# A change to a kernel

A Trainium2 kernel in raw Bass. Each change is traced through the code before it is run; then its result is given, and at the end why.

## The inputs

From the reference program:

~~~python
D_MODEL = 1024
BATCH = 1
SEQ = 256
DEPTH = 2
HEAD_DIM = 64
D_MIX = D_MODEL
A_WIDTH = D_MIX // 4
A_GROUPS = A_WIDTH // HEAD_DIM
CHUNK = 128
B_WIDTH = D_MIX // 2
B_HEADS = B_WIDTH // HEAD_DIM
DILATED_PATTERNS = ((128, 1), (512, 4), (2048, 16))
C_WIDTH = D_MIX - A_WIDTH - B_WIDTH
C_HEADS = C_WIDTH // HEAD_DIM
RET_CHUNK = 128
ROPE_BASE = 10000.0
IN_COLS = 2 * A_WIDTH + 3 * B_WIDTH + 4 * C_WIDTH
N_GROUPS = 4
EXPERTS_PER_GROUP = 4
N_EXPERTS = N_GROUPS * EXPERTS_PER_GROUP
TOP_K_INNER = 2
EXPERT_HIDDEN = D_MODEL // 2
EPS = 1e-6
kernel_name = 'hybrid_gmlp_dilated_retention_hmoe'
_drawn_inputs = setup_inputs
def setup_inputs(seed: int = 0) -> dict:
    key = jax.random.key(seed)
    ks = jax.random.split(key, 20)
    L, D = DEPTH, D_MODEL
    def nrm(k, shape, scale):
        return scale * jax.random.normal(k, shape, jnp.float32)
    return {
        'x': nrm(ks[0], (BATCH, SEQ, D), 1.0),
        'norm1': 1.0 + nrm(ks[1], (L, D), 0.05),
        'w_in': nrm(ks[2], (L, D, IN_COLS), D ** -0.5),
        'a_ln_g': 1.0 + nrm(ks[3], (L, A_WIDTH), 0.05),
        'a_ln_b': nrm(ks[4], (L, A_WIDTH), 0.02),
        'a_ws': nrm(ks[5], (L, A_GROUPS, CHUNK, CHUNK), CHUNK ** -0.5),
        'a_bs': 1.0 + nrm(ks[6], (L, A_GROUPS, CHUNK), 0.1),
        'ret_gn': 1.0 + nrm(ks[7], (L, C_WIDTH), 0.05),
        'w_out': nrm(ks[8], (L, D_MIX, D), D_MIX ** -0.5),
        'norm2': 1.0 + nrm(ks[9], (L, D), 0.05),
        'router_g': nrm(ks[10], (L, D, N_GROUPS), D ** -0.5),
        'router_gb': nrm(ks[11], (L, N_GROUPS), 0.01),
        'router_e': nrm(ks[12], (L, D, N_EXPERTS), D ** -0.5),
        'router_eb': nrm(ks[13], (L, N_EXPERTS), 0.01),
        'w_gate': nrm(ks[14], (L, N_EXPERTS, D, EXPERT_HIDDEN), D ** -0.5),
        'w_up': nrm(ks[15], (L, N_EXPERTS, D, EXPERT_HIDDEN), D ** -0.5),
        'w_down': nrm(ks[16], (L, N_EXPERTS, EXPERT_HIDDEN, D), EXPERT_HIDDEN ** -0.5),
        'final_norm': 1.0 + nrm(ks[17], (D,), 0.05),
    }
def setup_inputs(seed=0):
    import zlib
    import numpy as np
    out = dict(_drawn_inputs(seed))
    spreads = {}
    factors = {'a_ln_b': 4.402, 'router_gb': 2.902}
    for name, (base, spread) in spreads.items():
        noise = np.random.default_rng([zlib.crc32(name.encode()), seed]).standard_normal(out[name].shape)
        drawn = base * np.exp(spread * noise) if base else spread * noise
        out[name] = jnp.asarray(drawn.astype(out[name].dtype))
    for name, factor in factors.items():
        out[name] = (out[name] * factor).astype(out[name].dtype)
    return out
~~~

## The kernel

This version passes the check below. Parts that the changes do not touch are left out, as marked.

~~~python
import numpy as np
import concourse.bass as bass
from concourse import mybir
from contextlib import ExitStack
F32 = mybir.dt.float32
I32 = mybir.dt.int32
ALU = mybir.AluOpType
ACT = mybir.ActivationFunctionType
AX = mybir.AxisListType
P = 128
D = 1024
SEQ = 256
DEPTH = 2
T = SEQ // P
DC = D // P
HD = 64
# ... lines 17 to 19 left out
A_W, B_W, C_W = D // 4, D // 2, D // 4
GROUPS, PER_GROUP = 4, 4
EXPERTS = GROUPS * PER_GROUP
PAIRS = EXPERTS // 2
SLOTS = P // 2
ROUTE = GROUPS + EXPERTS
# ... lines 26 to 38 stand in the diff
        a, b = CONST_AT[name]
        c[:, a:b] = v.reshape(P, b - a)
    i = np.arange(P)
    put("ident", np.eye(P))
    def logc(t, s):
# ... lines 44 to 59 left out
        else:
            sw[m - half, m] = 1.0
# ... lines 62 to 68 stand in the diff
class Signal:
    def __init__(self, sem, turn, start=0):
        self.sem, self.turn, self.start = sem, turn, start
    def at(self, i, k):
        return i * self.turn + (k + self.start)
def hybrid_trunk(nc, x_in, norm1, w_in, a_ln_g, a_ln_b, a_ws, a_bs, ret_gn, w_out, norm2, router_g, router_gb,
                 router_e, router_eb, w_gate, w_up, w_down, final_norm, table, out):
    ctx = ExitStack()
    with ctx:
# ... lines 78 to 80 left out
        def signal(name, turn, start=0):
            return Signal(ctx.enter_context(nc.semaphore(name)), turn, start)
# ... lines 83 to 91 left out
        hT = sb("hT", [P, DC, SEQ])
        const = sb("const", [P, CONST_COLS])
        za = sb("za", [P, T, 2 * A_W])
        at = 0
# ... lines 96 to 106 left out
        work0 = sb("work0", [P, D])
        work1 = sb("work1", [P, D])
        work2 = sb("work2", [P, C_W * T])
# ... lines 110 to 116 left out
        gain1 = sb("gain1", [P, DC])
        gain2 = sb("gain2", [P, DC])
        rw = sb("rw", [P, DC, ROUTE])
        rb = sb("rb", [P, ROUTE])
        sumsq = sb("sumsq", [P, T])
        meansq = sb("meansq", [P, 8])
        rstd = sb("rstd", [P, 8])
        newton = sb("newton", [P, 8])
# ... lines 125 to 131 left out
        gsum = sb("gsum", [P, 8])
# ... lines 133 to 138 left out
        fullest = sb("fullest", [P, 1])
        more = sb("more", [P, 3])
        more_sum = sb("more_sum", [P, 1])
        last_f = sb("last_f", [P, 1])
        items = sb("items", [P, 2], I32)
        xT = sb("xT", [P, 2, DC, P])
# ... lines 145 to 150 stand in the diff
        psum = ctx.enter_context(nc.psum_tensor("psum", [P, 8, 512], F32))
# ... lines 152 to 168 stand in the diff
        probs_turned = signal("probs_turned", 2)
        probs_copied_a, probs_copied_d = signal("probs_copied_a", 2), signal("probs_copied_d", 2)
# ... lines 171 to 178 left out
        spatial_done = signal("spatial_done", 1)
        mix_ready = signal("mix_ready", 1)
# ... lines 181 to 191 stand in the diff
        up_loaded = [signal(f"up_loaded{b}", 16) for b in range(2)]
        down_loaded = [signal(f"down_loaded{b}", 32) for b in range(2)]
        gated, upped, gate_exp = signal("gated", 2, 4), signal("upped", 2, 4), signal("gate_exp", 1)
# ... lines 195 to 204 stand in the diff
        gate_d = w_gate.rearrange("l (q e) (p c) n -> (l q) p e c n", e=2, c=DC)
        up_d = w_up.rearrange("l (q e) (p c) n -> (l q) p e c n", e=2, c=DC)
        down_d = w_down.rearrange("l (q e) (p c) n -> (l q) p e c n", e=2, c=HC)
        BQ, BK, ZA, CQK, CVG, BV = range(6)
        PIECE_BANK = (0, 2, 0, 2, 0, 0)
# ... lines 210 to 214 left out
        def _(sp):
            sp.dma_start(x[:], x_in.rearrange("b (t p) d -> p (b t) d", p=P)).then_inc(x_loaded.sem, 16)
            sp.wait_ge(range_zeroed.sem, 1)
            with sp.Fori(0, DEPTH) as l:
                first = sp.value_load(items[0:1, 1:2], min_val=0, max_val=4 * PAIRS * DEPTH)
                def load_piece(j, src):
                    s = j % 2
                    if j < 2:
                        sp.wait_ge(downed.sem, downed.at(first, 0))
# ... lines 224 to 250 left out
                sp.wait_ge(attended.sem, attended.at(l, 2))
                settle(sp)
                load_halves(gate_w[1], gate_d, gate_loaded[1], None, None, l * PAIRS + 1)
                sp.wait_ge(out_done.sem, out_done.at(l, 2 * T))
                settle(sp)
                load_halves(down_w, down_d, down_loaded, None, None, l * PAIRS)
                sp.wait_ge(items_ready.sem, items_ready.at(l, 1))
                settle(sp)
                last = sp.value_load(items[0:1, 1:2], min_val=PAIRS, max_val=4 * PAIRS * DEPTH)
                def pair(g):
                    return sp.snap((g & (PAIRS - 1)) + l * PAIRS)
                with sp.Fori(first, last - 2, 2) as g0:
                    for o in range(2):
                        g = g0 + o
                        load_halves(gate_w[o], gate_d, gate_loaded[o], gated, g, pair(g + 2))
                        load_halves(up_w, up_d, up_loaded, upped, g, pair(g + 1))
# ... lines 267 to 275 stand in the diff
                row = lambda a: a[bass.ds(l, 1), :]
                pool.dma_start(gain1[:], norm1[bass.ds(l, 1)].rearrange("l (p c) -> (l p) c", c=DC)).then_inc(gain1_loaded.sem, 16)
                pool.dma_start(ws[:], a_ws[bass.ds(l, 1)].rearrange("l g t s -> (l t) g s")).then_inc(ws_loaded.sem, 16)
                for dst, src in [
# ... lines 280 to 283 left out
                    pool.dma_start(dst, src).then_inc(mix_params_loaded.sem, 16)
            load_mix_params(0)
            with pool.Fori(0, DEPTH) as l:
                step = [0]
                def link(ins):
# ... lines 289 to 295 stand in the diff
                        (rw[:, :, 0:GROUPS], router_g[bass.ds(l, 1)].rearrange("l (p c) n -> (l p) c n", c=DC)),
                        (rw[:, :, GROUPS:ROUTE], router_e[bass.ds(l, 1)].rearrange("l (p c) n -> (l p) c n", c=DC)),
                        (rb[:, 0:GROUPS], row(router_gb).to_broadcast([P, GROUPS])),
                        (rb[:, GROUPS:ROUTE], row(router_eb).to_broadcast([P, EXPERTS]))]:
                    pool.dma_start(dst, src).then_inc(route_params_loaded.sem, 16)
                pool.wait_ge(route_params_loaded.sem, route_params_loaded.at(l, route_params_loaded.turn))
                pool.tensor_tensor(rw[:], rw[:], gain2[:].unsqueeze(2).to_broadcast([P, DC, ROUTE]), ALU.mult).then_inc(rw_scaled.sem, 1)
# ... lines 303 to 308 left out
                pool.tensor_tensor(work0[:], work0[:], zf, ALU.mult).then_inc(gelu_arg.sem, 1)
                pool.wait_ge(gelu_rec.sem, gelu_rec.at(l, 1))
                pool.tensor_tensor(zf, zf, work1[:], ALU.mult).then_inc(gelu_done.sem, 1)
                pool.wait_ge(proj_copied_a.sem, proj_copied_a.at(l, CQK + 1))
                pool.wait_ge(proj_copied_d.sem, proj_copied_d.at(l, CQK + 1))
                pool.wait_ge(const_loaded.sem, 16)
                pool.tensor_tensor(rot[:], qkc[:], C("cos").unsqueeze(1).to_broadcast([P, 4, SEQ]), ALU.mult).then_inc(cos_done.sem, 1)
                pool.wait_ge(ln_scaled.sem, ln_scaled.at(l, 1))
                pool.wait_ge(mix_params_loaded.sem, mix_params_loaded.at(l, mix_params_loaded.turn))
                v = za[:, :, A_W:2 * A_W]
                link(pool.tensor_tensor(v, v, ln_g[:].unsqueeze(1).to_broadcast([P, T, A_W]), ALU.mult))
                pool.tensor_tensor(v, v, ln_b[:].unsqueeze(1).to_broadcast([P, T, A_W]), ALU.add).then_inc(vn_ready.sem, 1)
                pool.wait_ge(silu_rec.sem, silu_rec.at(l, 1))
                w2 = work2.rearrange("p (t n) -> p t n", t=T)
                link(pool.tensor_tensor(sgate[:], vgc[:, :, C_W:2 * C_W], w2, ALU.mult))
                pool.tensor_tensor(sgate[:], sgate[:], gn_g[:].unsqueeze(1).to_broadcast([P, T, C_W]), ALU.mult).then_inc(sgate_ready.sem, 1)
                pool.wait_ge(turned.sem, turned.at(l, 8))
                pool.wait_ge(rstd_ready.sem, rstd_ready.at(l, 1))
                settle(pool)
                for t in range(T):
                    ins = pool.tensor_scalar(h[:, t, :], x[:, t, :], rstd[:, t:t + 1], None, ALU.mult)
# ... lines 330 to 336 stand in the diff
            pool.dma_start(za.rearrange("p t n -> p (t n)"),
# ... lines 338 to 344 stand in the diff
                    act.wait_ge(turned.sem, turned.at(l, count))
                    act.activation(hT[:, 4 * b:4 * b + 4, t * P:(t + 1) * P], psum[:, 4 + bank, :].rearrange("p (c t) -> p c t", c=4),
                                   ACT.Copy).then_inc(turn_copied_a.sem, 1)
                def copy_piece(j, dst):
                    act.wait_ge(projected.sem, projected.at(l, j + 1))
                    act.activation(dst, psum[:, PIECE_BANK[j], :], ACT.Copy).then_inc(proj_copied_a.sem, 1)
                def exps(k):
                    act.wait_ge(masked.sem, masked.at(l, k + 1))
                    for j in range(4):
                        act.activation(scores[:, j, 0:P], scores[:, j, 0:P], ACT.Exp, bias=nmax[:, k, j:j + 1],
                                       accum_out=denom[:, k, j:j + 1])
# ... lines 356 to 358 left out
                def copy_probs(k):
                    act.wait_ge(probs_turned.sem, probs_turned.at(l, k + 1))
# ... lines 361 to 368 stand in the diff
                copy_piece(ZA, za[:, 0, :])
                copy_probs(0)
                act.wait_ge(gelu_arg.sem, gelu_arg.at(l, 1))
                act.activation(work1[:], work0[:], ACT.Exp, scale=-2.0 * float(np.sqrt(2.0 / np.pi))).then_inc(gelu_exp.sem, 1)
# ... lines 373 to 378 left out
                act.activation(work2.rearrange("p (t n) -> p t n", t=T), vgc[:, :, C_W:2 * C_W], ACT.Exp, scale=-1.0).then_inc(silu_exp.sem, 1)
                copy_piece(BV, vb[:, 0, :])
                copy_turned(0, 5)
# ... lines 382 to 388 stand in the diff
                act.activation(r["gexp"][:], r["gsh"][:], ACT.Exp)
                act.activation(r["e"][:], r["d"][:], ACT.Exp).then_inc(route_exps.sem, 1)
                def copy_pick(n, o):
                    act.wait_ge(pick_turned.sem, pick_turned.at(n, 1))
                    act.activation(pickT[:, o].rearrange("p t n -> p (t n)"), psum[:, 6, 0:SEQ], ACT.Copy).then_inc(pickT_ready.sem, 1)
                act.wait_ge(items_ready.sem, items_ready.at(l, 1))
                settle(act)
                first = act.value_load(items[0:1, 0:1], min_val=0, max_val=4 * PAIRS * DEPTH)
                last = act.value_load(items[0:1, 1:2], min_val=PAIRS, max_val=4 * PAIRS * DEPTH)
                copy_pick(first + l, 0)
                def item(g, o):
                    act.wait_ge(gated.sem, gated.at(g, 2))
                    act.activation(sig, psum[:, 0, :], ACT.Exp, scale=-1.0).then_inc(gate_exp.sem, 1)
# ... lines 402 to 406 left out
                        act.activation(y[:, n * COLS:(n + 1) * COLS], psum[:, 2 + n, :], ACT.Copy).then_inc(y_ready.sem, 1)
# ... lines 408 to 420 stand in the diff
                def turn(src, t):
                    for b in range(2):
                        for c in range(4 * b, 4 * b + 4):
                            ins = pe.transpose(psum[:, 4 + 2 * t + b, (c % 4) * P:(c % 4 + 1) * P], src[:, t, c::DC], ident)
                        ins.then_inc(turned.sem, 1)
                def piece_arrived(j):
                    pe.wait_ge(piece_loaded[j % 2].sem, piece_loaded[j % 2].at(l, 16 * (j // 2 + 1)))
                def project(j, between=None):
                    w, bank = piece[j % 2], PIECE_BANK[j]
# ... lines 430 to 433 left out
                    if j in (BQ, BK, CQK):
# ... lines 435 to 440 stand in the diff
                    else:
                        for t in range(T):
                            if t == 1 and between is not None:
# ... lines 444 to 477 left out
                def retain():
                    pe.wait_ge(decayed.sem, decayed.at(l, 1))
                    for j in range(4):
# ... lines 481 to 483 left out
                        pe.matmul(o, scores[:, j, P:2 * P], vgc[:, 0, v], start=True, stop=False)
# ... lines 485 to 494 stand in the diff
                ins.then_inc(ws_turned.sem, 1)
# ... lines 496 to 512 left out
                for j in range(4):
                    rows = slice(HD * (j % 2), HD * (j % 2 + 1))
                    q, kk = rot[rows, j // 2, :], rot[rows, 2 + j // 2, :]
                    bank = (2, 3, 6, 7)[j]
# ... lines 517 to 531 left out
                for t in range(T):
# ... lines 533 to 539 stand in the diff
                        for c in range(DC):
                            ins = pe.matmul(psum[:, 2 * t + n, :], hT[:, c, t * P:(t + 1) * P], piece[n][:, c, :],
                                            start=(c == 0), stop=(c == DC - 1))
                        ins.then_inc(out_done.sem, 1)
                for t in range(T):
                    pe.wait_ge(x_mixed.sem, x_mixed.at(l, t + 1))
                    turn(x, t)
                pe.wait_ge(rw_scaled.sem, rw_scaled.at(l, 1))
                for t in range(T):
                    pe.wait_ge(turn_copied_a.sem, turn_copied_a.at(l, 4 + 2 * t))
                    for c in range(DC):
                        ins = pe.matmul(psum[:, 0, t * ROUTE:(t + 1) * ROUTE], hT[:, c, t * P:(t + 1) * P], rw[:, c, :],
                                        start=(c == 0), stop=(c == DC - 1))
# ... lines 553 to 563 stand in the diff
                        for t in range(T):
                            ins = pe.matmul(psum[:, 4 + b, (c % 4) * P:(c % 4 + 1) * P], h[:, t, c::DC],
                                            pick[:, o, t].rearrange("p e s -> p (e s)"), start=(t == 0), stop=(t == T - 1))
                    ins.then_inc(gathered.sem, 1)
                def turn_pick(n, o):
                    pe.wait_ge(picked.sem, picked.at(n, 2))
                    for t in range(T):
# ... lines 571 to 580 stand in the diff
                                                w[:, e, c, :], start=(c == 0), stop=(c == DC - 1))
# ... lines 582 to 591 left out
                    pe.wait_ge(x_added.sem, x_added.at(g, 0))
# ... lines 593 to 615 left out
                last = pe.value_load(items[0:1, 1:2], min_val=PAIRS, max_val=4 * PAIRS * DEPTH)
# ... lines 617 to 621 left out
        def _(dve):
            V = nc.vector
            def inverse_roots(m, link):
# ... lines 625 to 627 left out
                for n in range(3):
# ... lines 629 to 633 left out
                    y0 = rstd[:, 0:m]
# ... lines 635 to 645 stand in the diff
                def link(ins):
                    step[0] += 1
                    ins.then_inc(v_step.sem, 1)
                    dve.wait_ge(v_step.sem, v_step.at(l, step[0]))
                def copy_piece(j, dst):
                    dve.wait_ge(projected.sem, projected.at(l, j + 1))
                    V.tensor_copy(dst, psum[:, PIECE_BANK[j] + 1, :]).then_inc(proj_copied_d.sem, 1)
                def mask(k):
                    dve.wait_ge(scored.sem, scored.at(l, k + 1))
                    logc = C("logc")
# ... lines 656 to 664 left out
                    V.tensor_reduce(nmax[:, k, 4:8], scores[:, :, P:3 * P], AX.X, ALU.max, negate=True).then_inc(masked.sem, 1)
# ... lines 666 to 668 left out
                def store_attention(k, bank):
                    link(V.reciprocal(rdenom[:, k, :], denom[:, k, :]))
                    dve.wait_ge(attended.sem, attended.at(l, k + 1))
                    dst = h[:, :, A_W:A_W + B_W].rearrange("p t (j e d) -> p t j e d", e=2, d=HD)[:, :, :, k, :]
# ... lines 673 to 680 stand in the diff
                    cols = slice(0, 2) if isinstance(col, int) else bass.ds(col, 2)
                    for t in range(T):
                        ins = V.tensor_tensor(pick[:, o, t], C("slot").unsqueeze(1).to_broadcast([P, 2, SLOTS]),
                                              r["rank"][:, t, cols].unsqueeze(2).to_broadcast([P, 2, SLOTS]), ALU.is_equal)
                        if t == 0:
# ... lines 686 to 691 stand in the diff
                        if t == 0:
                            plink(2, ins)
                    ins.then_inc(picked.sem, 1)
                    rk = r["rank"][:, :, cols]
                    plink(3, V.tensor_scalar(rk, rk, -float(SLOTS), None, ALU.add))
                def copy_tokens(n, o):
                    for b in range(2):
# ... lines 699 to 719 stand in the diff
                                C("causal").unsqueeze(1).to_broadcast([P, 4, P]), ALU.mult).then_inc(ws_masked.sem, 1)
# ... lines 721 to 726 left out
                V.reciprocal(work1[:], work1[:]).then_inc(gelu_rec.sem, 1)
# ... lines 728 to 731 left out
                V.tensor_tensor(partner, psum[:, 2:4, :].rearrange("p b (c t) -> p (b c) t", c=2),
                                C("sin").unsqueeze(1).to_broadcast([P, 4, SEQ]), ALU.mult).then_inc(swap_read.sem, 1)
                dve.wait_ge(swap_read.sem, swap_read.at(l, 1))
                dve.wait_ge(cos_done.sem, cos_done.at(l, 1))
                V.tensor_tensor(rot[:], rot[:], partner, ALU.add).then_inc(rotated.sem, 1)
# ... lines 737 to 789 left out
                V.memset(newton[:], 0.0).then_inc(mix_ready.sem, 1)
                for t in range(T):
                    dve.wait_ge(turned.sem, turned.at(l, 6 + 2 * t))
                    V.tensor_copy(hT[:, 4:8, t * P:(t + 1) * P],
                                  psum[:, 5 + 2 * t, :].rearrange("p (c t) -> p c t", c=4)).then_inc(turn_copied_d.sem, 1)
                for t in range(T):
# ... lines 796 to 801 left out
                    ins.then_inc(x_mixed.sem, 1)
                dve.wait_ge(squared.sem, squared.at(l, 1 + T))
                link(V.tensor_scalar(meansq[:, 0:T], sumsq[:], 1.0 / D, EPS, ALU.mult, ALU.add))
                inverse_roots(T, link).then_inc(rstd_ready.sem, 1)
# ... lines 806 to 859 stand in the diff
                dve.wait_ge(items_ready.sem, items_ready.at(l, 1))
                settle(dve)
                first = dve.value_load(items[0:1, 0:1], min_val=0, max_val=4 * PAIRS * DEPTH)
                last = dve.value_load(items[0:1, 1:2], min_val=PAIRS, max_val=4 * PAIRS * DEPTH)
                copy_tokens(first + l, 0)
                def item(g, o):
# ... lines 866 to 878 left out
                    for n in range(2):
                        for t in range(T):
# ... lines 881 to 883 left out
                            V.tensor_tensor(xs, psum[:, 6 + t, :], xs, ALU.add).then_inc(x_added.sem, 1)
                    dve.wait_ge(x_added.sem, x_added.at(g, 4))
                    assert istep[0] == VITEM, ("VITEM", istep[0])
# ... lines 887 to 904 stand in the diff
            for t in range(T):
                V.scalar_tensor_tensor(h[:, t, :], x[:, t, :], rstd[:, t:t + 1], za.rearrange("p t n -> p (t n)"),
                                       ALU.mult, ALU.mult).then_inc(out_ready.sem, 1)
# ... lines 908 to 919 left out
    args.append(nc.dram_tensor("table", (P, CONST_COLS), F32, kind="ExternalInput").ap())
# ... lines 921 to 923 left out
~~~

## The check

Each version is built for the chip and then run in the instruction-level simulator with its race detector on. The run must end, and the outputs must be finite and agree with the reference within bounds. A version can fail by a data race, a semaphore race, a deadlock, NaN or inf, wrong values, a read of memory that it has not written, or a refusal by the build. The simulator fills memory that was never written with NaN and refuses most reads of bytes that still belong to an earlier tile. The race detector takes semaphore waits and drains, with what follows from them, as order. Queue order serves between TensorE's matmuls and transposes, except in the row-tile case below; on another engine it does not order a compute instruction's write after an earlier compute instruction's read, whatever the distance. It also counts as data races, when nothing orders them, two engines on one PSUM bank and 32-partition quadrant, reads included; two matmuls from different row tiles of one tiling mode into one bank and quadrant; and two Pool instructions in which different Q7 cores both read or both write the same 16 partitions, the cores being counted from each operand's start partition. A wait on an engine's compute instruction covers its earlier compute instructions. Most reads of SBUF or PSUM bytes last written under another tensor's name are refused, padding included.

## Change 1, to the kernel above

~~~diff
--- before.py
+++ after.py
@@ -26,13 +26,14 @@
 EPS = 1e-6
 NEG = -1e30
 ROOT_MAGIC = float(0x5f3759df)
-CONST_PARTS = [("ident", P), ("logc", 3 * P), ("decay", 4 * 2 * P), ("cos", SEQ), ("sin", SEQ), ("swap", P),
-               ("before", P), ("ones", P), ("slot", SLOTS), ("prio", EXPERTS), ("causal", P)]
+CONST_PARTS = [("ident", P), ("ones", P), ("logc", 3 * P), ("decay", 4 * 2 * P), ("cos", SEQ), ("sin", SEQ), ("swap", P),
+               ("before", P), ("slot", SLOTS), ("prio", EXPERTS), ("causal", P)]
 CONST_AT, _n = {}, 0
 for _name, _w in CONST_PARTS:
     CONST_AT[_name] = (_n, _n + _w)
     _n += _w
 CONST_COLS = _n
+CONST_FIRST = 2 * P
 def constant_table():
     c = np.zeros((P, CONST_COLS), np.float32)
     def put(name, v):
@@ -62,7 +63,7 @@
     put("swap", sw)
     put("before", (i[:, None] < i[None, :]) * 1.0)
     put("ones", np.ones((P, P)))
-    put("slot", np.tile(np.arange(SLOTS), (P, 1)))
+    put("slot", np.tile(1 + np.arange(SLOTS), (P, 1)))
     put("prio", np.tile(EXPERTS - np.arange(EXPERTS), (P, 1)))
     put("causal", (i[:, None] <= i[None, :]) * 1.0)
     return c
@@ -145,6 +146,8 @@
         pick = wsT.rearrange("p g t -> p (g t)").rearrange("p (o t e s) -> p o t e s", o=2, t=T, e=2)
         pickw = sgate.rearrange("p t n -> p (t n)").rearrange("p (o t e s) -> p o t e s", o=2, t=T, e=2)
         pickT = work2.rearrange("p (o t s) -> p o t s", o=2, t=T)
+        spread = work2[:, 0:SEQ]
+        rstd_row = work2[:, SEQ:2 * SEQ]
         he, sig = work0[:, 0:HID], work0[:, HID:2 * HID]
         heT = scores.rearrange("p j s -> p (j s)")[:, 0:HID].rearrange("p (c s) -> p c s", c=HC)
         y = work1
@@ -152,17 +155,17 @@
         def C(name):
             a, b = CONST_AT[name]
             return const[:, a:b]
-        x_loaded, const_loaded = signal("x_loaded", 16), signal("const_loaded", 16)
+        x_loaded, ident_loaded, const_loaded = [signal(n, 16) for n in ("x_loaded", "ident_loaded", "const_loaded")]
         gain1_loaded, ws_loaded = signal("gain1_loaded", 16), signal("ws_loaded", 16)
         mix_params_loaded, route_params_loaded = signal("mix_params_loaded", 16 * 4), signal("route_params_loaded", 16 * 5)
         rw_scaled = signal("rw_scaled", 1)
         piece_loaded = [signal(f"piece_loaded{s}", 16 * 4) for s in range(2)]
         ws_turned, ws_masked = signal("ws_turned", 1), signal("ws_masked", 1)
-        x_ready, x_mixed = signal("x_ready", 1), signal("x_mixed", T)
-        squared = signal("squared", 1 + T)
-        norm_ready = signal("norm_ready", T)
+        x_mixed = signal("x_mixed", T)
+        squared, summed = signal("squared", 1 + T), signal("summed", 1)
+        spread_ready, rstd_spread = signal("spread_ready", 1), signal("rstd_spread", 1)
         turned = signal("turned", 12)
-        turn_copied_a, turn_copied_d = signal("turn_copied_a", 6), signal("turn_copied_d", 6)
+        turn_copied_a, turn_copied_d = signal("turn_copied_a", 6), signal("turn_copied_d", DC + T)
         projected = signal("projected", 6)
         proj_copied_a, proj_copied_d = signal("proj_copied_a", 6), signal("proj_copied_d", 6)
         scored, masked, exped = signal("scored", 2), signal("masked", 2), signal("exped", 2)
@@ -181,11 +184,9 @@
         out_done = signal("out_done", 2 * T)
         rstd_ready, tokens_ready = signal("rstd_ready", 1), signal("tokens_ready", 1)
         routed, route_args, route_exps = signal("routed", 1), signal("route_args", 1), signal("route_exps", 1)
-        assigned, ranked, items_ready = signal("assigned", 1), signal("ranked", 1), signal("items_ready", 1)
+        assigned, ranked, items_ready = signal("assigned", 1), signal("ranked", 2), signal("items_ready", 1)
         range_zeroed = signal("range_zeroed", 1)
-        layer_done = signal("layer_done", 1)
         settled = signal("settled", 0)
-        params_used = signal("params_used", 1)
         picked, gathered, xT_ready = signal("picked", 2), signal("gathered", 2), signal("xT_ready", 2)
         pick_turned, pickT_ready, v_pick = signal("pick_turned", 1), signal("pickT_ready", 1), signal("v_pick", 3)
         gate_loaded = [[signal(f"gate_loaded{o}{b}", 16) for b in range(2)] for o in range(2)]
@@ -195,10 +196,10 @@
         he_ready, he_turned, heT_ready = signal("he_ready", 1), signal("he_turned", 1), signal("heT_ready", 1)
         downed, y_ready = signal("downed", 2, 4), signal("y_ready", 2)
         scattered, x_added = signal("scattered", 4), signal("x_added", 4, 2)
-        VSTEPS, VITEM, GSTEPS = 122, 3, 4
+        VSTEPS, VITEM, GSTEPS = 107, 3, 4
         v_step, v_item = signal("v_step", VSTEPS), signal("v_item", VITEM)
         v_last, g_step = signal("v_last", 0), signal("g_step", GSTEPS)
-        out_ready, out_stored = signal("out_ready", 2), signal("out_stored", 16)
+        out_ready, out_stored = signal("out_ready", T), [signal(f"out_stored{t}", 16) for t in range(T)]
         final_loaded = signal("final_loaded", 16)
         w_in_p = w_in.rearrange("l (p c) n -> l p c n", c=DC)
         w_out_p = w_out.rearrange("l (p c) n -> l p c n", c=DC)
@@ -267,9 +268,12 @@
                         load_halves(down_w, down_d, down_loaded, downed, g, pair(g + 1))
                 load_halves(up_w, up_d, up_loaded, upped, last, l * PAIRS + PAIRS - 1, 2)
                 load_halves(down_w, down_d, down_loaded, downed, last, l * PAIRS + PAIRS - 1, 2)
-            sp.wait_ge(out_ready.sem, 2)
-            sp.dma_start(out.rearrange("b (t p) d -> p (b t) d", p=P), h[:]).then_inc(out_stored.sem, 16)
-            sp.wait_ge(out_stored.sem, 16)
+            out_t = out.rearrange("b (t p) d -> p (b t) d", p=P)
+            for t in range(T):
+                sp.wait_ge(out_ready.sem, t + 1)
+                sp.dma_start(out_t[:, t, :], h[:, t, :]).then_inc(out_stored[t].sem, 16)
+            for t in range(T):
+                sp.wait_ge(out_stored[t].sem, 16)
         @block.gpsimd
         def _(pool):
             def load_mix_params(l):
@@ -289,7 +293,7 @@
                     step[0] += 1
                     ins.then_inc(g_step.sem, 1)
                     pool.wait_ge(g_step.sem, g_step.at(l, step[0]))
-                pool.wait_ge(params_used.sem, params_used.at(l, 1))
+                pool.wait_ge(summed.sem, summed.at(l, 1))
                 row = lambda a: a[bass.ds(l, 1), :]
                 for dst, src in [
                         (gain2[:], norm2[bass.ds(l, 1)].rearrange("l (p c) -> (l p) c", c=DC)),
@@ -330,7 +334,7 @@
                 ins.then_inc(tokens_ready.sem, 1)
                 load_mix_params(pool.snap((l + 1) & (DEPTH - 1)))
                 assert step[0] == GSTEPS, ("GSTEPS", step[0])
-            pool.wait_ge(layer_done.sem, DEPTH)
+            pool.wait_ge(summed.sem, DEPTH + 1)
             pool.wait_ge(mix_params_loaded.sem, 16 * 4 * (DEPTH + 1))
             pool.wait_ge(gain1_loaded.sem, 16 * (DEPTH + 1))
             pool.wait_ge(ws_loaded.sem, 16 * (DEPTH + 1))
@@ -338,7 +342,13 @@
                            final_norm.rearrange("(a n) -> a n", a=1).to_broadcast([P, D])).then_inc(final_loaded.sem, 16)
         @block.scalar
         def _(act):
-            act.dma_start(const[:], table).then_inc(const_loaded.sem, 16)
+            act.dma_start(const[:, 0:CONST_FIRST], table[:, 0:CONST_FIRST]).then_inc(ident_loaded.sem, 16)
+            def square(t, dst):
+                act.activation(dst[:], x[:, t, :], ACT.Square, accum_out=sumsq[:, t:t + 1]).then_inc(squared.sem, 1)
+            act.wait_ge(x_loaded.sem, 16)
+            square(0, work0)
+            act.wait_ge(piece_loaded[0].sem, 16)
+            act.dma_start(const[:, CONST_FIRST:], table[:, CONST_FIRST:]).then_inc(const_loaded.sem, 16)
             with act.Fori(0, DEPTH) as l:
                 def copy_turned(bank, count):
                     t, b = bank // 2, bank % 2
@@ -361,8 +371,6 @@
                     for b in (0, 2):
                         ins = act.activation(probsT[:, k, b].rearrange("p j t -> p (j t)"), psum[:, 4 + b, :], ACT.Copy)
                     ins.then_inc(probs_copied_a.sem, 1)
-                act.wait_ge(x_ready.sem, x_ready.at(l, 1))
-                act.activation(work0[:], x[:, 0, :], ACT.Square, accum_out=sumsq[:, 0:1]).then_inc(squared.sem, 1)
                 copy_piece(BQ, qkb[:, 0:2, :].rearrange("p c t -> p (c t)"))
                 copy_piece(BK, qkb[:, 4:6, :].rearrange("p c t -> p (c t)"))
                 exps(0)
@@ -382,7 +390,7 @@
                 copy_turned(2, 7)
                 for t in range(T):
                     act.wait_ge(x_mixed.sem, x_mixed.at(l, t + 1))
-                    act.activation(work0[:] if t == 0 else work1[:], x[:, t, :], ACT.Square, accum_out=sumsq[:, t:t + 1]).then_inc(squared.sem, 1)
+                    square(t, (work0, work1)[t])
                     copy_turned(2 * t, 9 + 2 * t)
                     copy_turned(2 * t + 1, 10 + 2 * t)
                 act.wait_ge(route_args.sem, route_args.at(l, 1))
@@ -408,13 +416,16 @@
                 with act.Fori(first, last, 2) as g0:
                     for o in range(2):
                         item(act.snap(g0 + o), o)
+                act.wait_ge(x_added.sem, x_added.at(last, -1))
+                square(0, work0)
         @block.tensor
         def _(pe):
-            pe.wait_ge(const_loaded.sem, 16)
             for used in (gated, upped, downed):
                 for _ in range(used.start):
                     pe.nop().then_inc(used.sem, 1)
             ident = C("ident")
+            pe.wait_ge(ident_loaded.sem, 16)
+            pe.wait_ge(x_loaded.sem, 16)
             pe.wait_ge(range_zeroed.sem, 1)
             with pe.Fori(0, DEPTH) as l:
                 prev = pe.value_load(items[0:1, 1:2], min_val=0, max_val=4 * PAIRS * DEPTH)
@@ -435,6 +446,8 @@
                         for m in range(4):
                             o = psum[:, bank + m // 2, (m % 2) * SEQ:(m % 2 + 1) * SEQ]
                             for c in range(DC):
+                                if j == BQ and m == 0:
+                                    pe.wait_ge(turn_copied_d.sem, turn_copied_d.at(l, c + 1))
                                 ins = pe.matmul(o, w[:, c, m * P:(m + 1) * P], hT[:, c, :], start=(c == 0), stop=(c == DC - 1))
                             if m == 3:
                                 ins.then_inc(projected.sem, 1)
@@ -485,10 +498,12 @@
                         ins = pe.matmul(o, scores[:, j, 2 * P:3 * P], vgc[:, 1, v], start=False, stop=True)
                     ins.then_inc(retained.sem, 1)
                 for t in range(T):
-                    pe.wait_ge(norm_ready.sem, norm_ready.at(l, t + 1))
-                    turn(h, t)
-                pe.wait_ge(turn_copied_d.sem, turn_copied_d.at(l, 4))
+                    pe.wait_ge(x_added.sem, x_added.at(prev, t - 1))
+                    turn(x, t)
+                pe.wait_ge(spread_ready.sem, spread_ready.at(l, 1))
+                pe.matmul(psum[:, 3, 0:SEQ], C("ones"), spread, start=True, stop=True).then_inc(rstd_spread.sem, 1)
                 project(BQ)
+                pe.wait_ge(const_loaded.sem, 16)
                 pe.wait_ge(ws_loaded.sem, ws_loaded.at(l, 16))
                 for g in range(4):
                     ins = pe.transpose(psum[:, 7, g * P:(g + 1) * P], ws[:, g, :], ident)
@@ -533,7 +548,7 @@
                     turn(h, t)
                 for t in range(T):
                     pe.wait_ge(turn_copied_a.sem, turn_copied_a.at(l, t + 1))
-                    pe.wait_ge(turn_copied_d.sem, turn_copied_d.at(l, 5 + t))
+                    pe.wait_ge(turn_copied_d.sem, turn_copied_d.at(l, DC + t + 1))
                     for n in range(2):
                         if t == 0:
                             piece_arrived(6 + n)
@@ -553,11 +568,10 @@
                 ins.then_inc(routed.sem, 1)
                 pe.wait_ge(assigned.sem, assigned.at(l, 1))
                 asg = r["assign"]
-                pe.matmul(psum[:, 1, 0:16], C("before"), asg[:, 0, :], start=True, stop=True)
-                pe.matmul(psum[:, 1, 16:32], C("ones"), asg[:, 0, :], start=True, stop=False)
-                pe.matmul(psum[:, 1, 16:32], C("before"), asg[:, 1, :], start=False, stop=True)
-                pe.matmul(psum[:, 1, 32:48], C("ones"), asg[:, 0, :], start=True, stop=False)
-                pe.matmul(psum[:, 1, 32:48], C("ones"), asg[:, 1, :], start=False, stop=True).then_inc(ranked.sem, 1)
+                pe.matmul(psum[:, 1, 0:32], C("before"), asg[:].rearrange("p t e -> p (t e)"), start=True, stop=False)
+                pe.matmul(psum[:, 1, 16:32], C("ones"), asg[:, 0, :], start=False, stop=True).then_inc(ranked.sem, 1)
+                pe.matmul(psum[:, 2, 0:EXPERTS], C("ones"), asg[:, 0, :], start=True, stop=False)
+                pe.matmul(psum[:, 2, 0:EXPERTS], C("ones"), asg[:, 1, :], start=False, stop=True).then_inc(ranked.sem, 1)
                 pe.wait_ge(tokens_ready.sem, tokens_ready.at(l, 1))
                 def gather(n, o, b):
                     for c in range(4 * b, 4 * b + 4):
@@ -571,10 +585,11 @@
                         ins = pe.transpose(psum[:, 6, t * P:(t + 1) * P], pickw[:, o, t].rearrange("p e s -> p (e s)"), ident)
                     ins.then_inc(pick_turned.sem, 1)
                 def item(g, u, o):
-                    pe.wait_ge(xT_ready.sem, xT_ready.at(g + l, 2))
                     for bank, w, loaded, turn_of, done in ((0, gate_w[o], gate_loaded[o], u, gated), (1, up_w, up_loaded, g, upped)):
                         for c in range(DC):
                             if c % 4 == 0:
+                                if bank == 0:
+                                    pe.wait_ge(xT_ready.sem, xT_ready.at(g + l, c // 4 + 1))
                                 pe.wait_ge(loaded[c // 4].sem, loaded[c // 4].at(turn_of, 16))
                             for e in range(2):
                                 ins = pe.matmul(psum[e * SLOTS:(e + 1) * SLOTS, bank, :], xT[:, o, c, e * SLOTS:(e + 1) * SLOTS],
@@ -635,11 +650,14 @@
                 return ins
             V.memset(last_f[:], 0.0).then_inc(v_item.sem, 1)
             V.memset(items[:], 0).then_inc(range_zeroed.sem, 1)
-            V.memset(more_sum[:], 0.0).then_inc(params_used.sem, 1)
             for k in range(x_added.start):
                 V.memset(more[:, k:k + 1], 0.0).then_inc(x_added.sem, 1)
+            def square():
+                V.tensor_tensor_reduce(out=h[:, 1, :], in0=x[:, 1, :], in1=x[:, 1, :], scale=1.0, scalar=0.0,
+                                       op0=ALU.mult, op1=ALU.add, accum_out=sumsq[:, 1:2]).then_inc(summed.sem, 1)
             dve.wait_ge(x_loaded.sem, 16)
-            dve.wait_ge(const_loaded.sem, 16)
+            square()
+            dve.wait_ge(ident_loaded.sem, 16)
             dve.wait_ge(range_zeroed.sem, 1)
             with dve.Fori(0, DEPTH) as l:
                 step = [0]
@@ -673,8 +691,7 @@
                     V.tensor_tensor(dst, psum[:, bank, :].rearrange("p (t j d) -> p t j d", t=T, j=4),
                                     rdenom[:, k, :].rearrange("p (t j) -> p t j", t=T).unsqueeze(3).to_broadcast([P, T, 4, HD]),
                                     ALU.mult).then_inc(attn_stored.sem, 1)
-                prev = dve.value_load(items[0:1, 1:2], min_val=0, max_val=4 * PAIRS * DEPTH)
-                def pick_next(n, col, o):
+                def pick_next(n, col, o, between=None):
                     def plink(k, ins):
                         ins.then_inc(v_pick.sem, 1)
                         dve.wait_ge(v_pick.sem, v_pick.at(n, k))
@@ -686,6 +703,8 @@
                             plink(1, ins)
                     ins.then_inc(picked.sem, 1)
                     dve.wait_ge(picked.sem, picked.at(n, 1))
+                    if between is not None:
+                        between()
                     for t in range(T):
                         ins = V.tensor_tensor(pickw[:, o, t], pick[:, o, t],
                                               r["cw"][:, t, cols].unsqueeze(2).to_broadcast([P, 2, SLOTS]), ALU.mult)
@@ -699,21 +718,24 @@
                         dve.wait_ge(gathered.sem, gathered.at(n, b + 1))
                         V.tensor_tensor(xT[:, o, 4 * b:4 * b + 4, :], psum[:, 4 + b, :].rearrange("p (c s) -> p c s", c=4),
                                         gain2[:, 4 * b:4 * b + 4].unsqueeze(2).to_broadcast([P, 4, P]), ALU.mult).then_inc(xT_ready.sem, 1)
-                V.memset(newton[:], 0.0).then_inc(x_ready.sem, 1)
-                link(V.tensor_tensor_reduce(out=h[:, 1, :], in0=x[:, 1, :], in1=x[:, 1, :], scale=1.0, scalar=0.0,
-                                            op0=ALU.mult, op1=ALU.add, accum_out=sumsq[:, 1:2]))
                 dve.wait_ge(squared.sem, squared.at(l, 1))
-                dve.wait_ge(x_ready.sem, x_ready.at(l, 1))
+                dve.wait_ge(summed.sem, summed.at(l, 1))
                 link(V.tensor_scalar(meansq[:, 0:T], sumsq[:], 1.0 / D, EPS, ALU.mult, ALU.add))
                 link(inverse_roots(T, link))
-                for t in range(T):
-                    V.tensor_scalar(h[:, t, :], x[:, t, :], rstd[:, t:t + 1], None, ALU.mult).then_inc(norm_ready.sem, 1)
+                V.tensor_tensor(spread.rearrange("p (t q) -> p t q", t=T), C("ident").unsqueeze(1).to_broadcast([P, T, P]),
+                                rstd[:, 0:T].unsqueeze(2).to_broadcast([P, T, P]), ALU.mult).then_inc(spread_ready.sem, 1)
                 dve.wait_ge(gain1_loaded.sem, gain1_loaded.at(l, 16))
-                for k in range(4):
-                    t, b = k // 2, k % 2
-                    dve.wait_ge(turned.sem, turned.at(l, k + 1))
-                    V.tensor_tensor(hT[:, 4 * b:4 * b + 4, t * P:(t + 1) * P], psum[:, 4 + k, :].rearrange("p (c t) -> p c t", c=4),
-                                    gain1[:, 4 * b:4 * b + 4].unsqueeze(2).to_broadcast([P, 4, P]), ALU.mult).then_inc(turn_copied_d.sem, 1)
+                dve.wait_ge(turned.sem, turned.at(l, 4))
+                dve.wait_ge(rstd_spread.sem, rstd_spread.at(l, 1))
+                link(V.tensor_copy(rstd_row, psum[:, 3, 0:SEQ]))
+                for c in range(DC):
+                    for t in range(T):
+                        ins = V.scalar_tensor_tensor(hT[:, c, t * P:(t + 1) * P],
+                                                     psum[:, 4 + 2 * t + c // 4, (c % 4) * P:(c % 4 + 1) * P], gain1[:, c:c + 1],
+                                                     rstd_row[:, t * P:(t + 1) * P], ALU.mult, ALU.mult)
+                    ins.then_inc(turn_copied_d.sem, 1)
+                prev = dve.value_load(items[0:1, 1:2], min_val=0, max_val=4 * PAIRS * DEPTH)
+                dve.wait_ge(const_loaded.sem, 16)
                 copy_piece(BQ, qkb[:, 2:4, :].rearrange("p c t -> p (c t)"))
                 dve.wait_ge(ws_turned.sem, ws_turned.at(l, 1))
                 V.tensor_tensor(wsT[:], psum[:, 7, :].rearrange("p (g t) -> p g t", g=4),
@@ -806,54 +828,55 @@
                 dve.wait_ge(rstd_ready.sem, rstd_ready.at(l, 1))
                 dve.wait_ge(routed.sem, routed.at(l, 1))
                 R = {k: t[:] for k, t in r.items()}
-                for t in range(T):
-                    link(V.scalar_tensor_tensor(r["logit"][:, t, :], psum[:, 0, t * ROUTE:(t + 1) * ROUTE], rstd[:, t:t + 1],
-                                                rb[:], ALU.mult, ALU.add))
-                gl, el = r["logit"][:, :, 0:GROUPS], r["logit"][:, :, GROUPS:ROUTE]
+                def both(op):
+                    op(0)
+                    link(op(1))
+                both(lambda t: V.scalar_tensor_tensor(r["logit"][:, t, :], psum[:, 0, t * ROUTE:(t + 1) * ROUTE], rstd[:, t:t + 1],
+                                                      rb[:], ALU.mult, ALU.add))
+                gl = r["logit"][:, :, 0:GROUPS]
                 link(V.tensor_reduce(R["gmax"], gl, AX.X, ALU.max))
-                link(V.tensor_tensor(R["gsh"], gl, r["gmax"][:].to_broadcast([P, T, 4]), ALU.subtract))
-                link(V.tensor_tensor(R["geq"], gl, r["gmax"][:].to_broadcast([P, T, 4]), ALU.is_equal))
-                prio4 = C("prio")[:, 0:4].unsqueeze(1).to_broadcast([P, T, 4])
-                prio16 = C("prio").unsqueeze(1).to_broadcast([P, T, EXPERTS])
-                link(V.tensor_tensor(R["geq"], R["geq"], prio4, ALU.mult))
+                V.tensor_tensor(R["gsh"], gl, r["gmax"][:].to_broadcast([P, T, 4]), ALU.subtract)
+                both(lambda t: V.scalar_tensor_tensor(r["geq"][:, t, :], r["logit"][:, t, 0:GROUPS], r["gmax"][:, t, :],
+                                                      C("prio")[:, 0:GROUPS], ALU.is_equal, ALU.mult))
                 link(V.tensor_reduce(R["gp"], R["geq"], AX.X, ALU.max))
                 link(V.tensor_tensor(R["goh"], R["geq"], r["gp"][:].to_broadcast([P, T, 4]), ALU.is_equal))
                 link(V.tensor_scalar(R["gpen"], R["goh"], -NEG, NEG, ALU.mult, ALU.add))
-                for t in range(T):
-                    s4 = r["sel"][:, t].rearrange("p (g e) -> p g e", g=GROUPS)
-                    link(V.tensor_tensor(s4, r["logit"][:, t, GROUPS:ROUTE].rearrange("p (g e) -> p g e", g=GROUPS),
-                                         r["goh"][:, t].unsqueeze(2).to_broadcast([P, GROUPS, PER_GROUP]), ALU.mult))
-                    link(V.tensor_tensor(s4, s4, r["gpen"][:, t].unsqueeze(2).to_broadcast([P, GROUPS, PER_GROUP]), ALU.add))
+                both(lambda t: V.tensor_tensor(r["sel"][:, t].rearrange("p (g e) -> p g e", g=GROUPS),
+                                               r["logit"][:, t, GROUPS:ROUTE].rearrange("p (g e) -> p g e", g=GROUPS),
+                                               r["gpen"][:, t].unsqueeze(2).to_broadcast([P, GROUPS, PER_GROUP]), ALU.add))
                 for m, eq, pr, oh, sel in (("m1", "eq1", "p1", "oh1", "sel"), ("m2", "eq2", "p2", "oh2", "sel2")):
                     if sel == "sel2":
                         link(V.scalar_tensor_tensor(R["sel2"], R["oh1"], 3 * NEG, R["sel"], ALU.mult, ALU.add))
                     link(V.tensor_reduce(R[m], R[sel], AX.X, ALU.max))
-                    link(V.tensor_tensor(R[eq], R[sel], r[m][:].to_broadcast([P, T, EXPERTS]), ALU.is_equal))
-                    link(V.tensor_tensor(R[eq], R[eq], prio16, ALU.mult))
+                    both(lambda t: V.scalar_tensor_tensor(r[eq][:, t, :], r[sel][:, t, :], r[m][:, t, :], C("prio"),
+                                                          ALU.is_equal, ALU.mult))
                     link(V.tensor_reduce(R[pr], R[eq], AX.X, ALU.max))
                     link(V.tensor_tensor(R[oh], R[eq], r[pr][:].to_broadcast([P, T, EXPERTS]), ALU.is_equal))
                 V.tensor_tensor(R["assign"], R["oh1"], R["oh2"], ALU.add).then_inc(assigned.sem, 1)
                 V.tensor_tensor(R["d"], R["m2"], R["m1"], ALU.subtract).then_inc(route_args.sem, 1)
-                dve.wait_ge(route_exps.sem, route_exps.at(l, 1))
-                link(V.tensor_reduce(R["gsum"], R["gexp"], AX.X, ALU.add))
-                link(V.reciprocal(R["gw"], R["gsum"]))
-                link(V.tensor_scalar(R["e1"], R["e"], 1.0, None, ALU.add))
-                link(V.reciprocal(R["w1"], R["e1"]))
-                link(V.tensor_tensor(R["w1"], R["w1"], R["gw"], ALU.mult))
-                link(V.tensor_tensor(R["w2"], R["w1"], R["e"], ALU.mult))
-                link(V.tensor_tensor(R["cw"], R["oh1"], r["w1"][:].to_broadcast([P, T, EXPERTS]), ALU.mult))
-                link(V.tensor_tensor(R["t1"], R["oh2"], r["w2"][:].to_broadcast([P, T, EXPERTS]), ALU.mult))
-                link(V.tensor_tensor(R["cw"], R["cw"], R["t1"], ALU.add))
+                dve.wait_ge(assigned.sem, assigned.at(l, 1))
                 dve.wait_ge(ranked.sem, ranked.at(l, 1))
                 link(V.scalar_tensor_tensor(R["rank"], psum[:, 1, 0:32].rearrange("p (t e) -> p t e", t=T), 1.0, R["assign"],
                                             ALU.add, ALU.mult))
-                link(V.tensor_scalar(R["rank"], R["rank"], -1.0, None, ALU.add))
-                pick_next(prev + l, 0, 0)
-                link(V.tensor_reduce(fullest[:], psum[:, 1, 32:48], AX.X, ALU.max))
+                def combine_weights():
+                    dve.wait_ge(route_exps.sem, route_exps.at(l, 1))
+                    V.tensor_scalar(R["e1"], R["e"], 1.0, None, ALU.add)
+                    link(V.tensor_reduce(R["gsum"], R["gexp"], AX.X, ALU.add))
+                    V.reciprocal(R["gw"], R["gsum"])
+                    link(V.reciprocal(R["w1"], R["e1"]))
+                    link(V.tensor_tensor(R["w1"], R["w1"], R["gw"], ALU.mult))
+                    V.tensor_tensor(R["cw"], R["oh1"], r["w1"][:].to_broadcast([P, T, EXPERTS]), ALU.mult)
+                    link(V.tensor_tensor(R["w2"], R["w1"], R["e"], ALU.mult))
+                    link(V.tensor_tensor(R["t1"], R["oh2"], r["w2"][:].to_broadcast([P, T, EXPERTS]), ALU.mult))
+                    link(V.tensor_tensor(R["cw"], R["cw"], R["t1"], ALU.add))
+                pick_next(prev + l, 0, 0, combine_weights)
+                dve.wait_ge(ranked.sem, ranked.at(l, 2))
+                link(V.tensor_reduce(fullest[:], psum[:, 2, 0:EXPERTS], AX.X, ALU.max))
+                V.tensor_copy(items[:, 0:1], last_f[:])
                 for k in range(3):
-                    link(V.tensor_scalar(more[:, k:k + 1], fullest[:], SLOTS * (k + 1) + 0.5, float(PAIRS), ALU.is_gt, ALU.mult))
+                    ins = V.tensor_scalar(more[:, k:k + 1], fullest[:], SLOTS * (k + 1) + 0.5, float(PAIRS), ALU.is_gt, ALU.mult)
+                link(ins)
                 link(V.tensor_reduce(more_sum[:], more[:], AX.X, ALU.add))
-                link(V.tensor_copy(items[:, 0:1], last_f[:]))
                 link(V.scalar_tensor_tensor(last_f[:], last_f[:], float(PAIRS), more_sum[:], ALU.add, ALU.add))
                 V.tensor_copy(items[:, 1:2], last_f[:]).then_inc(items_ready.sem, 1)
                 assert step[0] == VSTEPS, ("VSTEPS", step[0])
@@ -887,18 +910,14 @@
                 with dve.Fori(first, last, 2) as g0:
                     for o in range(2):
                         item(dve.snap(g0 + o), o)
-                V.memset(newton[:], 0.0).then_inc(params_used.sem, 1)
-                dve.wait_ge(params_used.sem, params_used.at(l, 2))
-                V.memset(newton[:], 0.0).then_inc(layer_done.sem, 1)
-                dve.wait_ge(layer_done.sem, layer_done.at(l, 1))
+                square()
             step = [0]
             def link(ins):
                 step[0] += 1
                 ins.then_inc(v_last.sem, 1)
                 dve.wait_ge(v_last.sem, step[0])
-            for t in range(T):
-                link(V.tensor_tensor_reduce(out=h[:, t, :], in0=x[:, t, :], in1=x[:, t, :], scale=1.0, scalar=0.0,
-                                            op0=ALU.mult, op1=ALU.add, accum_out=sumsq[:, t:t + 1]))
+            dve.wait_ge(squared.sem, squared.at(DEPTH, 1))
+            dve.wait_ge(summed.sem, summed.at(DEPTH, 1))
             link(V.tensor_scalar(meansq[:, 0:T], sumsq[:], 1.0 / D, EPS, ALU.mult, ALU.add))
             link(inverse_roots(T, link))
             dve.wait_ge(final_loaded.sem, 16)
~~~

### Trace

1. The hunks in order:
   - Const table: `ones` moves to second place, `CONST_FIRST = 2 * P`, slot values become 1..64.
   - New views `spread` (work2 0:256) and `rstd_row` (256:512).
   - Semaphores: `ident_loaded`, `summed`, `spread_ready`, `rstd_spread` added; `turn_copied_d` turn 10; `ranked` turn 2; `x_ready`, `norm_ready`, `layer_done`, `params_used` removed.
   - VSTEPS 107; output stored per t.
   - Pool waits on `summed`.
   - ACT: split const DMA; squares before the loop and at the layer end.
   - PE: turns x instead of h, spreads rstd through bank 3, waits per c in BQ, ranks in banks 1 and 2, waits for xT by halves.
   - DVE: `square()`, hT scaling, `both`, shorter routing, `combine_weights` inside `pick_next`.

2. Does anything read const before it lands? Columns 0:256 are exactly ident and ones. PE waits `ident_loaded` and uses only those before `const_loaded`, which follows BQ. DVE uses ident for `spread`, and waits `const_loaded` before causal and logc. Pool keeps its wait before cos.

3. Can ACT's `piece_loaded[0] >= 16` hang, or be met by another DMA? Piece 0 needs `downed.at(0,0)` = 4, given by PE nops now issued before any PE wait, and `range_zeroed`, a DVE memset before its waits. `piece_arrived` counts one 16 per piece. Piece 2 reuses the slot PE reads for BQ, after PE itself waited for piece 0. The printed `load_piece` lines show only the j < 2 wait; slot reuse requires the projection first. Piece 0 alone meets the value.

4. Squares. `squared` gets 1 before the loop, then 2 + 1 per layer: 1, 3, 4, 6, 7. DVE waits `at(0,1)`=1, `at(0,3)`=3, `at(1,1)`=4, `at(1,3)`=6 and `at(2,1)`=7. `summed` goes 1, 2, 3; DVE waits 1, 2, 3 and Pool waits 1, 2 and DEPTH+1 = 3. All agree.

5. Is x complete where it is read? `x_added` has turn 4 and start 2, order (n,t) = (0,0),(0,1),(1,0),(1,1). After all items it is 4·last+2. `at(last,-1)` is 4·last+1: both halves of x[:,0] are done. `at(prev,0)` is 4·prev+2, which completes x[:,1]. In layer 0, prev=0 asks 1 then 2, and two memsets supply them. `x_loaded` is waited too.

6. Does dropping `norm_ready` expose banks 4 to 7? `turn(x,0)` writes 4 and 5, last read by `copy_tokens`; `turn(x,1)` writes 6 and 7, read by ACT's `copy_pick` and the x additions. The item's middle lines are left out. The printed last ACT instruction of an item is the y copy with `y_ready`, so a pick copy in the item precedes it. The y of n=1 feeds the (1,0) addition. On DVE, the printed tail after the additions is a wait and an assert, so token copies lie earlier. A wait on an engine's compute instruction covers its earlier compute instructions. Bank 3, from ACT's y copy, is covered alike.

7. Is `spread` safe against the extra pickT written by ACT in work2? DVE waits `squared.at(1,1)`=4, ACT's end-of-layer square, behind the item loop. Scatter reads of pickT ended before `x_added`. ACT's later silu write to work2 follows `projected`, hence `turn_copied_d` and the spread matmul.

8. Values: ones.T @ spread gives rstd[q,t] at column t·128+q on every partition. The copy out of bank 3 is linked. Each hT piece takes one PSUM tensor, gain1[:,c] as a pointer scalar and rstd_row from SBUF: legal for VectorE, which the Trainium skill's page "PSUM — Partial Sum Buffer" limits to one PSUM tensor input. c=0 uses bank 4 columns 0:128, c=3 columns 384:512, c=7 banks 5 and 7. BQ waits c+1 for m=0; by m=1 all 8 are in. BK's write to bank 3 follows the linked copy.

9. `turn_copied_d`: 8+2 = 10 per layer, and PE waits 9 and 10 for the mixed turns. The ws transposes to bank 7 follow BQ's c=7 wait.

10. VSTEPS: start 0 (one reduce link gone, one copy added); logits -1; gsh -1; geq -1; sel -3; eq twice -1 each; weights 9 to 6, -3; rank -1; more -2; items -1. That sums to -15, and 122-15 = 107.

11. Do unlinked pairs hide a dependency? `both` links op(1), covering op(0). e1 precedes the linked gsum; gw and w1 then read settled values; cw precedes linked w2 and t1. gsh reaches ACT through `route_args`. `items[:,0:1]` reads last_f before the linked `more`, so last_f's update is ordered. `assigned` is waited before rank reads assign.

12. Routing values: a chosen group has gpen 0, others -1e30, so dropping the product with goh leaves the same maxima. Priorities are positive, so is_equal times prio works. Rank is 0 if unassigned, else 1 upwards, matching slots 1..64; after -64, unassigned is negative and rank 65 becomes 1.

13. Bank 1: before over both t with start=True, then ones·asg0 accumulates only in 16:32, giving t=1 correctly. Columns 0:16 lack stop, which the same skill page says has no observable effect on hardware. Bank 2 is written while DVE may read bank 1, a different bank; `fullest` waits `ranked` 2. Bank 2's old readers ended before `x_mixed` 2.

14. PE's half wait: c=0 needs xT_ready 1, c=4 needs 2; each chunk's half has landed. Banks 0 and 1 are protected by the first token copy, adjacent to the second in DVE order. The earlier bank 0 and 1 routing reads precede it.

15. Does the new `square()` write of h[:,1] race? The extra gather read h, and DVE waited `gathered`; `x_added.at(g,4)` was waited. ACT's work0 write follows he's transposition through the last additions. The removed newton and more_sum memsets were signals: more_sum is written by its reduce, while newton's use lies in left-out lines; rstd there has no memset either. Pool's overwrite of gain2 and rw follows layer readers by `summed`.

16. End: h[:,1] is rewritten after `summed` 3; each store waits t+1 and has its own semaphore.

17. No step leaves a failure. The riskiest access is PE's x transposition into banks 4 to 7, closed by `pe.wait_ge(x_added.sem, x_added.at(prev, t - 1))`, with some doubt from left-out item lines. The version is forecast to pass.

Verdict before the run: it passes the check (chance of passing: 84 in 100).

### Result

The version passed the check.

## Why change 1 passed

A near version failed with a data race:

~~~text
PsumBankConflict: PSUM bank conflict (core 0): DVE READ(psum) and the earlier PE WRITE(psum) both use PSUM bank 1, partitions 0-31, and nothing orders them: the earlier instruction is PE instruction #343 and engine DVE is only synchronized with PE instructions through #341.
Prior Instruction I-1215 :  PE Matmult out=[dt.float32@psum_set+544:[[4096, 128], [1, 16]]] in=[dt.float32@r_assign_set+16:[[32, 128], [1, 16]], dt.float32@const_set+128:[[2640, 128], [1, 128]]] start_tensor_calc=False stop_tensor_calc=True tile_size=(128, 128) tile_position=(0, 0)  update:S[ranked]++1
[cut]
~~~

From that version to this one:

~~~diff
--- before.py
+++ after.py
@@ -571,6 +571,6 @@
                 pe.matmul(psum[:, 1, 0:32], C("before"), asg[:].rearrange("p t e -> p (t e)"), start=True, stop=False)
                 pe.matmul(psum[:, 1, 16:32], C("ones"), asg[:, 0, :], start=False, stop=True).then_inc(ranked.sem, 1)
-                pe.matmul(psum[:, 1, 32:48], C("ones"), asg[:, 0, :], start=True, stop=False)
-                pe.matmul(psum[:, 1, 32:48], C("ones"), asg[:, 1, :], start=False, stop=True).then_inc(ranked.sem, 1)
+                pe.matmul(psum[:, 2, 0:EXPERTS], C("ones"), asg[:, 0, :], start=True, stop=False)
+                pe.matmul(psum[:, 2, 0:EXPERTS], C("ones"), asg[:, 1, :], start=False, stop=True).then_inc(ranked.sem, 1)
                 pe.wait_ge(tokens_ready.sem, tokens_ready.at(l, 1))
                 def gather(n, o, b):
@@ -872,5 +872,5 @@
                 pick_next(prev + l, 0, 0, combine_weights)
                 dve.wait_ge(ranked.sem, ranked.at(l, 2))
-                link(V.tensor_reduce(fullest[:], psum[:, 1, 32:48], AX.X, ALU.max))
+                link(V.tensor_reduce(fullest[:], psum[:, 2, 0:EXPERTS], AX.X, ALU.max))
                 V.tensor_copy(items[:, 0:1], last_f[:])
                 for k in range(3):
~~~

The easiest place to break was the rank read. `ranked` now rises twice, and DVE reads `psum[:, 1, 0:32]` after `ranked.at(l, 1)`, while PE may still be running the two count matmuls. In this version those write `psum[:, 2, 0:EXPERTS]`, another bank, and the count is read only after `ranked.at(l, 2)`.

The near version kept the counts in `psum[:, 1, 32:48]`. Its message names PE #343, output at +544, which is bank 1 column 32, with `stop_tensor_calc=True` and `update:S[ranked]++1`: the second count matmul. DVE was ordered only through #341, two instructions earlier, which is the first `ranked` increment. The DVE read is not named; likely it is the `R["rank"]` read. Disjoint columns did not help.

The deciding rule is that two engines may not use one PSUM bank and quadrant unordered. The message shows it, and the skill page on PSUM states it for the chip as `PSUM_COLLISION`. The kernel before the change also had the counts in bank 1, but its only `ranked` increment sat on the last of the five matmuls, so DVE's wait covered every write.

Bank 2's own users are ordered by `x_mixed` before it and `xT_ready` after it. The chip was not run.

The trace in hindsight. Step 13 decided it: "Bank 2 is written while DVE may read bank 1, a different bank; `fullest` waits `ranked` 2". That is the very split the near version lacked. The recount gives 15 links removed net (1+1+1+3+2+3+1+2+1), so 107; `squared` is waited at 1, 3, 4, 6 and 7; `x_added.at(last, -1)` is 4·last+1; `turn_copied_d` gets 10 per layer. Step 17 ranked the x transposes as the riskiest access, while the near run shows a failure at bank 1. Steps 3, 6, 14 and 15 leaned in part on left-out lines, of piece loading, the item bodies and newton's use; the pass settles those doubts for the simulator.

To carry over. When one semaphore increment over a group of matmuls is split so that another engine may read early, check that the matmuls still running write a different PSUM bank or 32-partition quadrant from the one being read; disjoint columns of one bank and quadrant are not enough.
